# A change to a kernel

A Trainium2 kernel in Tile for eight cores. Each change is traced through the code before it is run; then its result is given, and at the end why.

## The inputs

From the reference program:

~~~python
D_MODEL = 2048
BATCH = 1
SEQ = 256
DEPTH = 2
CTX_LEN = 256
GRID_W = 64
Q_BLOCK = 128
ROPE_THETA = 10000.0
EPS = 1e-6
GQA_HEADS = 8
GQA_KV_HEADS = 2
GQA_GROUP = GQA_HEADS // GQA_KV_HEADS
GQA_HEAD_DIM = 128
GQA_WIDTH = GQA_HEADS * GQA_HEAD_DIM
MLA_HEADS = 8
MLA_NOPE_DIM = 128
MLA_ROPE_DIM = 64
MLA_QK_DIM = MLA_NOPE_DIM + MLA_ROPE_DIM
MLA_V_DIM = 128
MLA_Q_RANK = 512
MLA_KV_RANK = 512
MLA_WIDTH = MLA_HEADS * MLA_V_DIM
D_MIX = GQA_WIDTH + MLA_WIDTH
IN_SIZES = (GQA_WIDTH, GQA_KV_HEADS * GQA_HEAD_DIM, GQA_KV_HEADS * GQA_HEAD_DIM, GQA_WIDTH,
            MLA_Q_RANK, MLA_KV_RANK, MLA_ROPE_DIM, MLA_WIDTH)
D_IN = GQA_WIDTH + 2 * GQA_KV_HEADS * GQA_HEAD_DIM + GQA_WIDTH + MLA_Q_RANK + MLA_KV_RANK + MLA_ROPE_DIM + MLA_WIDTH
kernel_name = "hybrid_gqa_mla_prefix_dit"
_drawn_inputs = setup_float32
def setup_float32(seed: int = 0) -> dict:
    key = jax.random.key(0)
    ks = jax.random.split(key, 16)
    f = jnp.float32
    nrm = lambda k, shape, s: jax.random.normal(k, shape, f) * s
    return {
        "x": nrm(ks[0], (BATCH, SEQ, D_MODEL), 1.0),
        "c": nrm(ks[1], (BATCH, D_MODEL), 1.0),
        "ctx": nrm(ks[2], (BATCH, CTX_LEN, D_MODEL), 1.0),
        "c_ctx": nrm(ks[3], (D_MODEL,), 1.0),
        "w_ada": nrm(ks[4], (DEPTH, D_MODEL, 3 * D_MODEL), 0.5 * D_MODEL ** -0.5),
        "b_ada": nrm(ks[5], (DEPTH, 3 * D_MODEL), 0.01),
        "norm_g": 1.0 + nrm(ks[6], (DEPTH, D_MODEL), 0.02),
        "w_in": nrm(ks[7], (DEPTH, D_MODEL, D_IN), D_MODEL ** -0.5),
        "q_gain": 1.0 + nrm(ks[8], (DEPTH, GQA_HEAD_DIM), 0.02),
        "k_gain": 1.0 + nrm(ks[9], (DEPTH, GQA_HEAD_DIM), 0.02),
        "cq_gain": 1.0 + nrm(ks[10], (DEPTH, MLA_Q_RANK), 0.02),
        "ckv_gain": 1.0 + nrm(ks[11], (DEPTH, MLA_KV_RANK), 0.02),
        "w_uq": nrm(ks[12], (DEPTH, MLA_Q_RANK, MLA_HEADS * MLA_QK_DIM), MLA_Q_RANK ** -0.5),
        "w_ukv": nrm(ks[13], (DEPTH, MLA_KV_RANK, MLA_HEADS * (MLA_NOPE_DIM + MLA_V_DIM)), MLA_KV_RANK ** -0.5),
        "w_out": nrm(ks[14], (DEPTH, D_MIX, D_MODEL), D_MIX ** -0.5),
        "final_g": 1.0 + nrm(ks[15], (D_MODEL,), 0.02),
    }
def setup_float32(seed=0):
    import zlib
    import numpy as np
    out = dict(_drawn_inputs(seed))
    spreads = {}
    factors = {'ctx': 3.851,
     'b_ada': 8.0,
     'norm_g': 8.0,
     'q_gain': 8.0,
     'k_gain': 8.0,
     'cq_gain': 8.0,
     'ckv_gain': 8.0,
     'w_uq': 3.664,
     'final_g': 2.746}
    for name, (base, spread) in spreads.items():
        noise = np.random.default_rng([zlib.crc32(name.encode()), seed]).standard_normal(out[name].shape)
        drawn = base * np.exp(spread * noise) if base else spread * noise
        out[name] = __import__('jax').numpy.asarray(drawn.astype(out[name].dtype))
    for name, factor in factors.items():
        out[name] = (out[name] * factor).astype(out[name].dtype)
    return out
def setup_inputs():
    return {k: jnp.asarray(v).astype(jnp.bfloat16) for k, v in setup_float32(0).items()}
~~~

## The kernel

This version passes the check below. Parts that the changes do not touch are left out, as marked.

~~~python
from contextlib import ExitStack
import numpy as np
import concourse.bass as bass
from concourse import mybir
F32 = mybir.dt.float32
F32R = mybir.dt.float32r
F16 = mybir.dt.float16
BF16 = mybir.dt.bfloat16
AF = mybir.ActivationFunctionType
ALU = mybir.AluOpType
AX = mybir.AxisListType
D = 2048
# ... lines 13 to 36 left out
def kernel(tc, ins, outs):
    nc = tc.nc
    out = outs[0]
    V, S, PE, G = nc.vector, nc.scalar, nc.tensor, nc.gpsimd
    pid = nc.partition_id()
    half = pid // 4
    with ExitStack() as es:
# ... lines 44 to 46 left out
        wk = es.enter_context(tc.sbuf_pool(name="wk", bufs=1))
        sm = es.enter_context(tc.sbuf_pool(name="sm", bufs=4))
        pmm = es.enter_context(tc.psum_pool(name="pmm", bufs=2))
        pss = es.enter_context(tc.psum_pool(name="pss", bufs=3))
        pat = es.enter_context(tc.psum_pool(name="pat", bufs=2))
        pbs = es.enter_context(tc.psum_pool(name="pbs", bufs=1))
        def mmp(shape, name="mm"):
            return pmm.tile(shape, F32, name=name, tag="mm")
        def ssp(shape, name="ss"):
            return pss.tile(shape, F32, name=name, tag="ss")
        def atp(shape, name="at"):
            return pat.tile(shape, F32, name=name, tag="at")
# ... lines 59 to 73 left out
        def send(pairs):
            sem = next(sems)
            tot = 0
            for dst, src, pat_ in pairs:
                tot += cc.remote_dma_broadcast_einops(dst, src, remote_sem=sem, repeat=pat_)
# ... lines 79 to 83 left out
        S.dma_start(out=c_sb[:, 0, :], in_=ins["c_ctx"][:].rearrange("(p k) -> p k", k=16))
        S.dma_start(out=c_sb[:, 1, :], in_=ins["c"][0, :].rearrange("(p k) -> p k", k=16))
# ... lines 86 to 122 left out
        def load_x(t):
            src = ins["ctx"][0, t * 128:(t + 1) * 128, :] if t < 2 else ins["x"][0, (t - 2) * 128:(t - 1) * 128, :]
# ... lines 125 to 127 left out
        S.dma_start(out=row2[0:6, :], in_=ins["b_ada"][:, :].rearrange("l (s c) -> (l s) c", s=3)[:, bass.ds(pid * 256, 256)])
        S.dma_start(out=row2[6:8, :], in_=ins["norm_g"][:, bass.ds(pid * 256, 256)])
        S.dma_start(out=row2[8:9, :], in_=ins["final_g"][bass.ds(pid * 256, 256)].rearrange("(o d) -> o d", o=1))
# ... lines 131 to 135 left out
        gates = {"src": None}
        def gate(t):
            if gates["src"] is not None:
                G.tensor_copy(t[0:1, 0, 0:1], gates["src"])
# ... lines 140 to 154 left out
        def load_win(l, names, d):
            wr = ins["w_in"][l, :, :].rearrange("(k p) n -> p k n", p=128)
            shapes = {
                "c": (OFF_C + pid * 128, 128),
                "kv": (OFF_KV + (pid % 4) * 128, 128),
                "kr": (OFF_KR, 64),
                "q": (OFF_Q + pid * 128, 128),
                "g": (OFF_G + pid * 128, 128),
                "m": (OFF_M + pid * 128, 128),
            }
            for nm in names:
                off, n = shapes[nm]
                t = gate(wpool.tile([128, 16, n], BF16, name=f"w{nm}{l}", tag=f"w{nm}"))
                nc.sync.dma_start(out=t[:], in_=wr[:, :, bass.ds(off, n)] if nm != "kr" else wr[:, :, off:off + n])
                d[nm] = t
            return d
# ... lines 171 to 183 left out
        wada0 = load_ada(0, (1,), {})
        load_ada(0, (0,), wada0)
        ident = const.tile([128, 128], BF16, name="ident")
        V.tensor_copy(ident[:], identf)
        ident16 = const.tile([128, 128], F16, name="ident16")
        V.tensor_copy(ident16[:], identf)
        onesb = const.tile([128, 128], BF16, name="onesb")
        V.memset(onesb[:], 1.0)
        onesf = const.tile([128, 128], F32, name="onesf")
        V.memset(onesf[:], 1.0)
        onesr = const.tile([128, 128], F32R, name="onesr")
        V.tensor_copy(onesr[:], onesf[:])
        onesD = const.tile([8, 128], F32R, name="onesD")
        V.tensor_scalar(onesD[:], onesf[0:8, :], 1.0 / D, None, op0=ALU.mult)
# ... lines 198 to 201 left out
        for h_ in range(2):
            G.tensor_copy(swap[:, h_ * 64:(h_ + 1) * 64], identf[:, (1 - h_) * 64:(2 - h_) * 64])
            G.tensor_copy(swap64t[:, h_ * 32:(h_ + 1) * 32], identf[0:64, (1 - h_) * 32:(2 - h_) * 32])
# ... lines 205 to 221 left out
        S.activation(sil[:, 0, :], cflat, AF.Exp, scale=-1.0)
        S.activation(sil[:, 0, :], sil[:, 0, :], AF.Ln, bias=onesf[:, 0:1])
        S.activation(sil[:, 1, :], sil[:, 0, :], AF.Exp, scale=-1.0)
# ... lines 225 to 227 left out
        V.tensor_copy(sce[:, :, 0, :], sv)
        V.tensor_tensor(sce[:, :, 1, :], sv, sce[:, :, 0, :], op=ALU.subtract)
        col2 = const.tile([128, 2, 9], F32, name="col2")
        def col2_mm():
            colp = atp([128, 64], "colp")
            for b in range(2):
                PE.matmul(colp[:, b * 9:(b + 1) * 9], row2[:, b * 128:(b + 1) * 128], ident[0:9, 0:9], start=True, stop=True)
            V.tensor_copy(col2[:], colp[:, 0:18].rearrange("p (b n) -> p b n", b=2))
            V.tensor_scalar(col2[:, :, 1:6:3], col2[:, :, 1:6:3], 1.0, None, op0=ALU.add)
        sce_t = {"t": sce}
        gbc = const.tile([128, 2, 256], F32, name="gbc")
# ... lines 239 to 247 stand in the diff
            for b in range(2):
                for k in range(16):
                    w_ = ws[s][:, k, :] if s < 2 else ws[s][k // 8][:, k % 8, :]
                    PE.matmul(ps[:, b, :], w_[:, b * 128:(b + 1) * 128], sce_t["t"][:, k, :, :].rearrange("p h j -> p (h j)"), start=(k == 0), stop=(k == 15))
            sb = sm.tile([128, 2, 4], F32, name="adas", tag="adas")
            V.tensor_copy(sb[:], ps[:])
            return sb
        s_own = [None, None]
        def ada_sc(l, ws):
            msg = msg0 if l == 0 else const.tile([128, 2, 2, 2], F32, name=f"ada_msg{l}")
            for s, o in ((0, 1), (1, 0)):
                p = ada_part(s, ws)
                for b in range(2):
                    V.scalar_tensor_tensor(msg[:, b, o, :], p[:, b, 0:2], col2[:, b, l * 3 + s:l * 3 + s + 1], p[:, b, 2:4], op0=ALU.add, op1=ALU.add)
                    if s == 1:
                        V.tensor_scalar(msg[:, b, o, :], msg[:, b, o, :], col2[:, b, 6 + l:7 + l], None, op0=ALU.mult)
            s_own[l] = msg
            send([(ada_all[l][:], msg[:].rearrange("p b s j -> p (b s j)"), "R p f -> S p R f")])
        def ada_gate(l, ws):
            t = const.tile([128, 2, 2], F32, name=f"gate{l}")
            p = ada_part(2, ws)
            for b in range(2):
                V.scalar_tensor_tensor(t[:, b, :], p[:, b, 0:2], col2[:, b, l * 3 + 2:l * 3 + 3], p[:, b, 2:4], op0=ALU.add, op1=ALU.add)
            return t
        msg0 = const.tile([128, 2, 2, 2], F32, name="ada_msg0")
        s_own[0] = msg0
        gates["src"] = None
# ... lines 275 to 277 left out
        def shift_cols(l, late=None):
# ... lines 279 to 283 left out
            V.tensor_tensor(t[:, :, 1, :], a, t[:, :, 0, :], op=ALU.subtract)
            return t
        def rstd_into(r, ps, scale=1.0, pw=-0.5):
            S.activation(r, ps, AF.Ln, scale=scale, bias=epst[:])
            S.activation(r, r, AF.Exp, scale=pw)
        rbc = big.tile([128, 2, 256], F32, name="rbc")
        rflat = rbc[:].rearrange("p j f -> p (j f)")
        xlo = big.tile([128, 2, 16, 256], BF16, name="xlo", tag="xlo")
        h16 = xlo[:].bitcast(F16)
        def xt(t, eng):
            j, tt = t // 2, t % 2
            for k4 in range(4):
                ps = (mmp if k4 % 2 else ssp)([128, 4, 128], "xtp")
                for kk in range(4):
                    k = k4 * 4 + kk
                    PE.matmul(ps[:, kk, :], x_t[t][:, k * 128:(k + 1) * 128], ident[:], start=True, stop=True)
                dst = xlo[:, j, k4 * 4:k4 * 4 + 4, tt * 128:(tt + 1) * 128]
                (S.copy if eng[k4] == "S" else V.tensor_copy)(dst, ps[:])
        ssq = const.tile([128, 4], F32, name="ssq")
        ssqs = [ssq[:, t:t + 1] for t in range(4)]
        def rows_stat(t):
            junk = y_all[t // 2][t % 2][:].rearrange("p k f -> p (k f)")
            S.activation(junk, x_t[t][:], AF.Square, accum_out=ssqs[t])
# ... lines 307 to 312 stand in the diff
        win0 = load_win(0, ("c", "q", "kv", "kr"), {})
        krtab = np.zeros((64, 8, 2, 64), np.float32)
        krtab[:, 0:4, 0] = 1.0
        for r in range(4):
            krtab[:, 4 + r, 0] = c64[:, r * 64:(r + 1) * 64]
            krtab[:, 4 + r, 1] = s64[:, r * 64:(r + 1) * 64]
        krt = const.tile([64, 2, 64], F32, name="krt")
        nc.sync.dma_start(out=krt[:], in_=nc.inline_tensor(krtab, name="krtab_d")[:, bass.ds(pid, 1), :, :].squeeze(1))
        load_win(0, ("g",), win0)
        gates["src"] = None
        load_ada(1, (1,), wada1)
# ... lines 324 to 326 left out
        G.tensor_tensor(asp[:, 1], asp[:, 0], a0[:, :, 0, :], op=ALU.subtract)
        G.tensor_tensor(asp[:, 2], asp[:, 0], asp[:, 1], op=ALU.subtract)
        G.tensor_tensor(asp[:, 3], a0[:, :, 0, :], asp[:, 2], op=ALU.subtract)
        def hk(E, k):
            for s_, dst in ((2, lambda k: h_full[:, :, k, :]), (3, hlo)):
                for j in range(2):
                    o, i, c_ = dst(k)[:, j, :], xlo[:, j, k, :], asp[:, s_, k, j:j + 1]
                    if E is S:
                        S.activation(o, i, AF.Copy, scale=c_)
# ... lines 336 to 338 left out
        def hlo(k):
            i = k // 4
            if i not in hls:
                hls[i] = big.tile([128, 2, 4, 256], F16, name=f"hl{i}", tag=f"x_t{i}")
            return hls[i][:, :, k % 4, :]
        def h16k(E, k):
            for j in range(2):
                o, i, c_ = h16[:, j, k, :], xlo[:, j, k, :], a0[:, k, 0, j:j + 1]
                if E is S:
                    S.activation(o, i, AF.Copy, scale=c_)
                else:
                    E.tensor_scalar(o, i, c_, None, op0=ALU.mult)
        def rstd_dg(ts):
            for t in ts:
                dg = wk.tile([128, 128], F32, name="dg", tag="f1k", bufs=4)
                V.tensor_scalar(dg[:], identf, ssqs[t], None, op0=ALU.mult)
                dgs[t] = dg
        def rstd_mm(ts):
            if "rp" not in hold:
                hold["rp"] = atp([128, 512], "rxp")
            for t in ts:
                PE.matmul(hold["rp"][:, t * 128:(t + 1) * 128], onesf[:], dgs[t][:], start=True, stop=True)
        dgs = {}
        hold = {}
# ... lines 363 to 366 left out
        G.tensor_scalar(cose[:], cos128, 1.0, flag[:, 2:3], op0=ALU.subtract, op1=ALU.mult)
        col1 = const.tile([128, 24], F32, name="col1")
        def col1_mm():
            colq = atp([128, 24], "colq")
            PE.matmul(colq[:, 0:20], row1[:], ident[0:20, 0:20], start=True, stop=True)
            V.tensor_copy(col1[:, 0:20], colq[:, 0:20])
            PE.matmul(colq[:, 20:24], swap128, col1[:, 0:4], start=True, stop=True)
            V.tensor_copy(col1[:, 20:24], colq[:, 20:24])
            V.tensor_scalar(kg[:], col1[:, 2:4], 1.0, flag[:, 1:2], op0=ALU.subtract, op1=ALU.mult)
            V.tensor_scalar(kg[:], kg[:], 1.0, None, op0=ALU.add)
        def make_tabs(l):
            qt = const.tile([128, 2, 256], F32, name=f"qtab{l}", tag="qtab")
            kt = const.tile([128, 2, 256], F32, name=f"ktab{l}", tag="ktab")
            cg = const.tile([128, 1], F32, name=f"cgain{l}")
            V.tensor_copy(cg[:], col1[:, bass.ds(pid + half * 4 + (4 + 4 * l), 1)])
            E = G if l == 0 else V
            E.tensor_scalar(kt[:, 0, :], cose[:], 1.0, kg[:, l:l + 1], op0=ALU.add, op1=ALU.mult)
# ... lines 384 to 391 left out
        def biases(bsum, win, shf, pb, names):
            ids = []
            for nm in names:
# ... lines 395 to 397 left out
                for k in range(KT):
                    PE.matmul(pb[:m, i, :], win[nm][:, k, :m], shf[:, k, :, :].rearrange("p h j -> p (h j)"), start=(k == 0), stop=(k == KT - 1))
            for m, lo_, hi_ in ((128, 0, 2), (64, 2, 3), (128, 3, 6)):
                g_ = [i for i in ids if lo_ <= i < hi_]
                if not g_:
                    continue
                lo_, hi_ = g_[0], g_[-1] + 1
                braw = sm.tile([128, 6, 4], F32, name="braw", tag="braw", bufs=2)
                V.tensor_copy(braw[:m, lo_:hi_, :], pb[:m, lo_:hi_, :])
                V.tensor_tensor(bsum[:m, lo_:hi_, :], braw[:m, lo_:hi_, 0:2], braw[:m, lo_:hi_, 2:4], op=ALU.add)
        win1 = {}
        bsum0 = const.tile([128, 6, 2], F32, name="bsum0")
        bsum1 = const.tile([128, 6, 2], F32, name="bsum1")
        xT = big.tile([128, 2, 512], F32, name="xT")
        xn = big.tile([128, 2, 256], F32, name="xn")
# ... lines 413 to 418 left out
        class Layer:
            def __init__(L, l, win, bsum, tabs):
                L.l, L.win, L.bsum = l, win, bsum
                L.qtab, L.ktab, L.cgain = tabs
                L.lo = 0 if l == 0 else 256
                L.nq = 512 - L.lo
                L.hl = l == 0
                L.nhl = 2 if L.hl else 1
                L.tok_q = lambda h, k: h[:, l:2, k, :]
                L.cm = wk.tile([128, 2, 512], F16, name="cm", tag="cm")
                L.gs = {}
                L.PT = {}
                L.ym = [[wk.tile([128, 256], F16, name=f"ym{j}{hd}", tag=f"ym{j}{hd}") for hd in range(2)] for j in range(2)]
            def buf(L, i):
                if L.hl:
                    return h_full[:].bitcast(F32).rearrange("p j k f -> p (j k f)")[:, i * 512:(i + 1) * 512]
                if "scr" not in hold:
                    hold["scr"] = big.tile([128, 8, 512], F32, name="scr", tag="xlo")
                return hold["scr"][:, i, :]
            def gemm(L, ps, nm, tok, src, ks=range(KT), first=True, last=True):
                m = 64 if nm == "kr" else 128
                for k in ks:
                    PE.matmul(ps, L.win[nm][:, k, :m], tok(src, k), start=(first and k == 0), stop=(last and k == KT - 1))
            def gate_mm(L, nm, ks):
                if nm not in L.gs:
                    L.gs[nm] = (mmp if nm == "m" else ssp)([128, 512], "gp")
                L.gemm(jv(L.gs[nm][:, :L.nq]), nm, L.tok_q, h16 if L.hl else h_full, ks)
            def gate_pre(L, nm, b0):
                V.tensor_tensor(L.buf(b0)[:, L.lo:], L.gs[nm][:, :L.nq], rflat[:, L.lo:], op=ALU.mult)
            def gate_neg(L, nm="gm"):
                if "nb" not in L.__dict__:
                    L.nb = sm.tile([128, 2, 2], F32, name="gnb", tag="gnb", bufs=1)
                for n_ in nm:
                    i = "gm".index(n_)
                    V.tensor_scalar(L.nb[:, i, :], L.bsum[:, 4 + i, :], -1.0, None, op0=ALU.mult)
            def gate_act1(L, nm, b0, b1):
                gu, ge = L.buf(b0), L.buf(b1)
                for j in range(L.l, 2):
                    js = slice(j * 256, (j + 1) * 256)
                    S.activation(ge[:, js], gu[:, js], AF.Exp, scale=-1.0, bias=L.nb[:, "gm".index(nm), j:j + 1])
            def gate_act2(L, nm, b0, b1):
                ge = L.buf(b1)
                S.activation(ge[:, L.lo:], ge[:, L.lo:], AF.Ln, bias=onesf[:, 0:1])
                S.activation(ge[:, L.lo:], ge[:, L.lo:], AF.Exp, scale=-1.0)
            def gate_fin(L, nm, b0, b1):
                t = wk.tile([128, 512], F16, name="gs" + nm, tag="gs" + nm)
                for j in range(L.l, 2):
# ... lines 466 to 489 stand in the diff
                csr = wk.tile([1, 512], F32R, name="csr", tag="f2k", bufs=4)
                S.copy(csr[:], csp[0:1, :])
                send([
                    (c_all[:, :, 0:L.nhl, :], L.cm[:, 0:L.nhl, :], "R p h f -> S p R h f"),
                    (cs_all[:], csr[:], "R p f -> S (R p) f"),
                ])
            def kv_evac1(L):
                ku = L.ku = wk.tile([128, 256], F32 if L.hl else F32R, name="ku", tag="f1k" if L.hl else "f1kr", bufs=4 if L.hl else 2)
                V.tensor_tensor(ku[:], L.kvp[:], rbc[:, bass.ds(half, 1), :].squeeze(1), op=ALU.mult)
                V.tensor_scalar(ku[:], ku[:], L.bsum[:, 1, bass.ds(half, 1)], None, op0=ALU.add)
                L.ksq = wk.tile([128, 256], F32R, name="ksq", tag="f1kr", bufs=2)
                S.activation(L.ksq[:], ku[:], AF.Square)
                kru = L.kru = wk.tile([128, 64], F32, name="kru", tag="kru")
                V.tensor_tensor(kru[:64, :], L.krp[:64, :], rflat[:64, bass.ds(pid * 64, 64)], op=ALU.mult)
                V.tensor_scalar(kru[:64, :], kru[:64, :], L.bsum[:64, 2, bass.ds(half, 1)], None, op0=ALU.add)
            def kv_mid(L):
                L.kst = atp([128, 256], "kst")
                PE.matmul(L.kst[:], onesr[:], L.ksq[:], start=True, stop=True)
                L.krot = atp([128, 320], "krot")
                PE.matmul(L.krot[:, 0:256], swap128 if L.hl else swr[:], L.ku[:], start=True, stop=True)
                PE.matmul(L.krot[:64, 256:320], swap64, L.kru[:64, :], start=True, stop=True)
            def kv_evac2(L):
                ku, kru = L.ku, L.kru
                krs = wk.tile([128, 256], F32, name="krs", tag="f1k", bufs=4)
                rstd_into(krs[:], L.kst[:], scale=1.0 / 128, pw=flag[:, 0:1])
                V.tensor_tensor(ku[:], ku[:], L.ktab[:, 0, :], op=ALU.mult)
                kt2 = wk.tile([128, 256], F32, name="kt2", tag="f1k", bufs=4)
                V.tensor_tensor(kt2[:], L.krot[:, 0:256], L.ktab[:, 1, :], op=ALU.mult)
                V.tensor_tensor(ku[:], ku[:], kt2[:], op=ALU.add)
                krt2 = wk.tile([128, 64], F32, name="krt2", tag="krt2")
                V.tensor_tensor(kru[:64, :], kru[:64, :], krt[:, 0, :], op=ALU.mult)
                V.tensor_tensor(krt2[:64, :], L.krot[:64, 256:320], krt[:, 1, :], op=ALU.mult)
                if L.hl:
                    V.tensor_tensor(ku[:], ku[:], krs[:], op=ALU.mult)
                    S.copy(kvm[:, 0, 0:256], ku[:])
                    V.tensor_tensor(kru[:64, :], kru[:64, :], krt2[:64, :], op=ALU.add)
                    S.copy(kvm[:64, 0, 256:320], kru[:64, :])
                    V.tensor_tensor(kvm[:, 1, 0:256], ku[:], kvm[:, 0, 0:256], op=ALU.subtract)
                    V.tensor_tensor(kvm[:64, 1, 256:320], kru[:64, :], kvm[:64, 0, 256:320], op=ALU.subtract)
                else:
                    V.tensor_tensor(kvm[:64, 0, 256:320], kru[:64, :], krt2[:64, :], op=ALU.add)
                    V.tensor_tensor(kvm[:, 0, 0:256], ku[:], krs[:], op=ALU.mult)
                send([(kv_all[:, :, 0:L.nhl, :], kvm[:, 0:L.nhl, :], "R p h f -> S p R h f")])
            def q_evac1(L):
# ... lines 534 to 536 left out
                V.tensor_tensor(qu[:, lo:], L.qp[:, :L.nq], rflat[:, lo:], op=ALU.mult)
                for j in range(L.l, 2):
                    V.tensor_scalar(qu[:, j * 256:(j + 1) * 256], qu[:, j * 256:(j + 1) * 256], L.bsum[:, 3, j:j + 1], None, op0=ALU.add)
                L.qsq = wk.tile([128, 512], F32R, name="qsq", tag="f2k", bufs=4)
                S.activation(L.qsq[:, lo:], qu[:, lo:], AF.Square)
                L.qT = wk.tile([128, 2, 512], F16, name="qT", tag="qT")
                if L.hl:
                    S.activation(L.qT[:, 0, 0:256], qu[:, 0:256], AF.Copy, scale=col1[:, 0:1])
                    V.scalar_tensor_tensor(L.qT[:, 1, 0:256], qu[:, 0:256], col1[:, 0:1], L.qT[:, 0, 0:256], op0=ALU.mult, op1=ALU.subtract)
            def q_mid(L):
                L.stp = atp([128, 4, 2], "stp")
                for t in range(L.lo // 128, 4):
                    PE.matmul(L.stp[:, t, :], L.qsq[:, t * 128:(t + 1) * 128], onesr[:, 0:2], start=True, stop=True)
                L.qrot = atp([128, 256], "rot")
                PE.matmul(L.qrot[:], swap128, L.qu[:, 256:512], start=True, stop=True)
            def q_evac2(L):
                t0 = L.lo // 128
                L.sq = sm.tile([128, 4, 1], F32, name="sq", tag="sq", bufs=1)
                S.activation(L.sq[:, t0:, :], L.stp[:, t0:, 0:1], AF.Ln, scale=1.0 / 128, bias=epst[:])
                S.activation(L.sq[:, t0:, :], L.sq[:, t0:, :], AF.Exp, scale=-0.5)
                L.rope(L.qT[:, :, 256:512], L.qu[:, 256:512], L.qrot[:], 128, L.qtab[:, 0, :], L.qtab[:, 1, :])
                V.tensor_scalar(L.sq[:, t0:, :], L.sq[:, t0:, :], 128 ** -0.5, None, op0=ALU.mult)
            def rope(L, dst, src, rp, n, cosT, sinT):
                t2 = wk.tile([128, 256], F32, name="rt2", tag="f1k", bufs=4)
                V.tensor_tensor(src, src, cosT, op=ALU.mult)
# ... lines 562 to 581 left out
            def v_copy(L):
                L.vraw = wk.tile([128, 2, 256], F16, name="vraw", tag="vraw")
                V.tensor_copy(L.vraw[:], kvv[:, bass.ds(half + 2, 1), :, 0, 0:256].squeeze(1))
# ... lines 585 to 597 left out
            def kn_mm(L):
                L.knp = mmp([128, 512], "knp")
                L.up(L.knp[:], lambda kk: L.wukv[:, kk, 0:128], 4, 0)
            def kn_evac(L):
                L.kn = wk.tile([128, 2, 512], F16, name="kn", tag="kn")
                if L.hl:
                    L.knf = L.buf(2)
                    V.tensor_tensor(L.knf, L.knp[:], L.rckv, op=ALU.mult)
                    S.copy(L.kn[:, 0, :], L.knf)
                else:
                    V.tensor_tensor(L.kn[:, 0, :], L.knp[:], L.rckv, op=ALU.mult)
            def kn_lo(L):
                G.tensor_tensor(L.kn[:, 1, :], L.knf, L.kn[:, 0, :], op=ALU.subtract)
            def qr_mm(L):
                L.qrp = pbs.tile([128, 512], F32, name="qrp", tag="pb")
                L.up(L.qrp[:64, :L.nq], lambda kk: L.wuq[:, kk, 128:192], 0, L.lo)
            def qr_evac(L):
                L.qr0 = L.buf(3)
                L.qr = wk.tile([64, 2, 512], F16, name="qr", tag="qr")
                S.copy(L.qr0[:64, L.lo:], L.qrp[:64, :L.nq])
            def qn_mm(L, part):
                if part[0] == 0:
                    L.qnp = mmp([128, 512], "qnp")
                L.up(L.qnp[:, :L.nq], lambda kk: L.wuq[:, kk, 0:128], 0, L.lo, part)
            def qn_evac(L):
                L.qn = wk.tile([128, 2, 512], F16, name="qn", tag="cm")
                S.copy(L.qn[:, 0, L.lo:], L.qnp[:, :L.nq])
                if L.hl:
                    V.tensor_tensor(L.qn[:, 1, L.lo:], L.qnp[:, :L.nq], L.qn[:, 0, L.lo:], op=ALU.subtract)
            def qr_mid(L):
                L.rrot = mmp([128, 256], "rot")
                PE.matmul(L.rrot[:64, :], swap64, L.qr0[:64, 256:512], start=True, stop=True)
            def qr_rope(L):
                if L.hl:
                    S.copy(L.qr[:, 0, 0:256], L.qr0[:64, 0:256])
                    V.tensor_tensor(L.qr[:, 1, 0:256], L.qr0[:64, 0:256], L.qr[:, 0, 0:256], op=ALU.subtract)
                L.rope(L.qr[:, :, 256:512], L.qr0[:64, 256:512], L.rrot[:64, :], 64, cos64, sin64)
            def vm_mm(L):
                L.vmp = pbs.tile([128, 4, 128], F32, name="vmp", tag="pb")
                for t in range(4):
                    for kk in range(4):
                        PE.matmul(L.vmp[:, t, :], c_all[:, 4 + kk, 0, t * 128:(t + 1) * 128], L.wukv[:, kk, 128:256], start=(kk == 0), stop=(kk == 3))
            def vm_evac(L):
                L.vm = wk.tile([128, 4, 128], F16, name="vm", tag="vm")
                V.tensor_tensor(L.vm[:], L.vmp[:], L.scq[:, :, 1:2].to_broadcast([128, 4, 128]), op=ALU.mult)
        class Unit:
# ... lines 644 to 647 left out
            def score(u):
                L = u.L
                u.sp = ssp([128, 2, 256], "sp")
                sp, na, ts_ = u.sp, u.nb // 2, slice(u.t * 128, (u.t + 1) * 128)
                items = []
                for a, b in ((0, 0), (1, 0), (0, 1)) if L.hl else ((0, 0),):
                    if u.hd == 0:
                        items.append((sp[:, :na, :], L.qT[:, a, ts_], kvv[:, bass.ds(half, 1), 0:na, b, 0:256].squeeze(1)))
                    else:
                        items.append((sp[:, :na, :].rearrange("p a f -> p (a f)"), L.qn[:, a, ts_], L.kn[:, b, :256 * na]))
                        items.append((sp[:, :na, :].rearrange("p a (r f) -> p (a r) f", f=64), L.qr[:, a, ts_], kv_all[:64, 0:4 * na, b, 256:320]))
                for i, (o, w, m) in enumerate(items):
                    PE.matmul(o, w, m, start=(i == 0), stop=(i == len(items) - 1))
            def soft(u):
                L = u.L
                sp = u.sp[:].rearrange("p a f -> p (a f)")[:, :u.nkv]
                sc = L.sq[:, u.t, :] if u.hd == 0 else L.sqm[:, u.t, :]
                nm = sm.tile([128, 1], F32, name="nm", tag="nm")
                V.tensor_reduce(nm[:], sp, axis=AX.X, op=ALU.max, negate=True)
                nbias = sm.tile([128, 1], F32, name="nbias", tag="nbias")
                V.tensor_tensor(nbias[:], nm[:], sc, op=ALU.mult)
                u.P = wk.tile([128, 512], F16, name="P", tag="P", bufs=3)
                u.sume = sm.tile([128, 1], F32, name="sume", tag="sume")
                S.activation(u.P[:, :u.nkv], sp, AF.Exp, scale=sc, bias=nbias[:], accum_out=u.sume[:])
            def norm(u):
                ri = sm.tile([128, 1], F32, name="ri", tag="ri")
                V.reciprocal(ri[:], u.sume[:])
                u.dgp = wk.tile([128, 128], F16, name="dgp", tag="dgp", bufs=2)
                V.tensor_scalar(u.dgp[:], ident16[:], ri[:], None, op0=ALU.mult)
            def trans(u):
                u.ptp = atp([128, 4, 128], "ptp")
                for b in range(u.nb):
                    PE.matmul(u.ptp[:, b, :], u.P[:, b * 128:(b + 1) * 128], u.dgp[:], start=True, stop=True)
            def pcopy(u, E=None):
                key = (u.hd, u.j)
                if u.tt == 0:
                    u.L.PT[key] = wk.tile([128, 4, 256], F16, name="PT", tag="PT", bufs=2)
                dst = u.L.PT[key][:, :u.nb, u.tt * 128:(u.tt + 1) * 128]
                (V.tensor_copy if (u.tt == 0 or E is V) else S.copy)(dst, u.ptp[:, :u.nb, :])
            def av(u):
                L = u.L
                PT, vv = L.PT[(u.hd, u.j)], L.vg if u.hd == 0 else L.vm
                u.op = atp([128, 256], "op")
                for b in range(u.nb):
                    PE.matmul(u.op[:], vv[:, b, :], PT[:, b, :], start=(b == 0), stop=(b == u.nb - 1))
            def out(u):
                y = u.L.ym[u.j][u.hd]
                V.tensor_tensor(y[:], u.op[:], u.L.gs["gm"[u.hd]][:, u.j * 256:(u.j + 1) * 256], op=ALU.mult)
                send([(y_all[u.j][u.hd][:], y[:], "R p f -> S p R f")])
        def xop():
            for b in range(2):
                ps = mmp([128, 512], "xop")
                for t in range(4):
                    PE.matmul(ps[:, t * 128:(t + 1) * 128], xo[:, t, b * 128:(b + 1) * 128], ident[:], start=True, stop=True)
                S.copy(xT[:, b, :], ps[:])
        def outp(hd, j, b):
            ps = mmp([128, 256], "wop")
            for r in range(8):
                PE.matmul(ps[:], hold["wout0"][hd][:, r, b * 128:(b + 1) * 128], y_all[j][hd][:, r, :], start=(r == 0), stop=(r == 7))
            xs_ = xT[:, b, j * 256:(j + 1) * 256]
            V.scalar_tensor_tensor(xs_, ps[:], hold["gate0"][:, b, j:j + 1], xs_, op0=ALU.mult, op1=ALU.add)
            return xs_
        def loads_mla0():
            gates["src"] = L.cm[0:1, 1, 511:512]
            L.wuq, L.wukv = load_mla(0)
            gates["src"] = None
        def loads0():
            gates["src"] = kvm[0:1, 1, 256:257]
            load_win(0, ("m",), win0)
            gates["src"] = None
            nc.sync.dma_start(out=xo[:, 0:2, :], in_=ins["ctx"][0, :, :].rearrange("(t p) d -> p t d", p=128)[:, :, bass.ds(pid * 256, 256)])
            nc.sync.dma_start(out=xo[:, 2:4, :], in_=ins["x"][0, :, :].rearrange("(t p) d -> p t d", p=128)[:, :, bass.ds(pid * 256, 256)])
            load_ada(0, (2,), wada0)
            load_ada(1, (0,), wada1)
            hold["wout0"] = load_wout(0)
            load_win(1, ("c", "kv", "kr", "q"), win1)
# ... lines 724 to 734 stand in the diff
            gates["src"] = kvm[0:1, 0, 0:1]
            gates["src"] = None
            hold["wout1"] = load_wout(1)
        col1_mm()
        tabs0 = make_tabs(0)
        xt(1, "VVVS")
        rows_stat(1)
        shf0 = const.tile([128, 16, 2, 2], F16, name="shf0")
        S.copy(shf0[:, :, 0, :], a0[:, :, 1, :])
        xt(2, "VSVS")
        xt(3, "VSVS")
# ... lines 746 to 750 left out
        cp = mmp([128, 512], "cp")
        qp = ssp([128, 512], "qp")
        def gk(ps, nm, tok, ks):
            m = 64 if nm == "kr" else 128
            for k in ks:
                for src in (h_full[:, :, k, :], hlo(k)):
                    n_ = cnt.get(nm, 0)
                    cnt[nm] = n_ + 1
                    PE.matmul(ps, win0[nm][:, k, :m], tok(src), start=(n_ == 0), stop=(n_ == 31))
        def gc(*ks):
            gk(jv(cp[:]), "c", lambda h: h, ks)
# ... lines 762 to 764 left out
        pb = pbs.tile([128, 6, 4], F32, name="pb", tag="pb")
# ... lines 766 to 769 left out
        V.tensor_tensor(shf0[:, :, 1, :], a0[:, :, 1, :], shf0[:, :, 0, :], op=ALU.subtract)
# ... lines 771 to 781 left out
        rstd_into(rflat, hold["rp"][:], scale=1.0 / D)
# ... lines 783 to 792 left out
        biases(bsum0, win0, shf0, pb, ("c",))
# ... lines 794 to 798 left out
        L = Layer(0, win0, bsum0, tabs0)
        L.cp, L.qp = cp, qp
        L.kvp = mmp([128, 256], "kvp")
        L.krp = ssp([128, 64], "krp")
        L.c_evac1()
# ... lines 804 to 814 left out
        L.kv_evac1()
        gq(6, 7, 8, 9, 10)
        L.kv_mid()
# ... lines 818 to 822 left out
        biases(bsum0, win0, shf0, pb, ("q", "g"))
        L.q_evac1()
        L.gate_mm("g", range(10))
        L.gate_neg("g")
        L.q_mid()
        L.gate_mm("g", range(10, 16))
        L.q_evac2()
        L.gate_pre("g", 4)
        U = [Unit(L, hd, j, tt) for hd in range(2) for j in range(2) for tt in range(2)]
        L.v_copy()
        U[0].score()
        U[1].score()
        U[0].soft()
        L.kn_mm()
        U[1].soft()
        L.v_mm()
        U[0].norm()
        U[0].trans()
        U[1].norm()
        U[2].score()
        U[1].trans()
        U[0].pcopy()
        U[2].soft()
        U[1].pcopy()
        biases(bsum0, win0, shf0, pb, ("m",))
        L.kn_evac()
        U[3].score()
        L.qr_mm()
        U[2].norm()
        U[3].soft()
        U[2].trans()
        L.qr_evac()
        L.qn_mm((0, 1))
        U[2].pcopy()
        U[3].norm()
        L.gate_act1("g", 4, 5)
        U[3].trans()
        L.kn_lo()
        L.qn_evac()
        L.qr_mid()
        U[3].pcopy()
        L.qr_rope()
        L.gate_act2("g", 4, 5)
        L.gate_neg("m")
        L.vm_mm()
        L.gate_fin("g", 4, 5)
        L.gate_mm("m", range(0, 8))
        U[1].av()
        U[1].out()
        U[3].av()
        U[3].out()
        loads_a(L.ym[1][0][0:1, 0:1])
        L.gate_mm("m", range(8, 16))
        L.gate_pre("m", 6)
        L.vm_evac()
        L.gate_act1("m", 6, 7)
        U[4].score()
        U[4].soft()
        U[5].score()
        L.gate_act2("m", 6, 7)
        U[5].soft()
# ... lines 884 to 911 stand in the diff
        outp(0, 1, 1)
        xm = [wk.tile([128, 2, 256], F16, name="xm", tag=("vraw", "vg")[j]) for j in range(2)]
        xq = {}
        def xo1(j, b):
            xs_ = outp(1, j, b)
            xq[j, b] = wk.tile([128, 256], BF16, name="xq", tag="xq", bufs=2)
            S.activation(xq[j, b][:], xs_, AF.Square)
            V.tensor_scalar(xm[j][:, b, :], xs_, s_own[1][:, b, 0, j:j + 1], None, op0=ALU.mult)
        def xsend(j):
            xsp = atp([128, 256], "xsp")
            for b in range(2):
                PE.matmul(xsp[0:1, :], onesb[:, 0:1], xq[j, b][:], start=(b == 0), stop=(b == 1))
            xr = wk.tile([1, 256], F32R, name="xr", tag="f1kr", bufs=2)
            V.tensor_copy(xr[:], xsp[0:1, :])
            send([
                (x_all[j], xm[j][:].rearrange("p b f -> p (b f)"), "R p f -> S p R f"),
                (xs_all[j][:], xr[:], "R p f -> S (R p) f"),
            ])
        xo1(0, 0)
        xo1(0, 1)
        xsend(0)
        xo1(1, 0)
        xo1(1, 1)
        xsend(1)
# ... lines 936 to 949 stand in the diff
            rp = atp([128, 256], "rxp")
            PE.matmul(rp[:], onesD[:], xs_all[j][:], start=True, stop=True)
            rstd_into(rbc[:, j, :], rp[:])
# ... lines 953 to 970 stand in the diff
        L.q_evac1()
        L.gate_mm("g", range(16))
        L.q_mid()
        L.gate_neg()
        L.q_evac2()
# ... lines 976 to 1027 stand in the diff
            for r in range(8):
                PE.matmul(ps[:], y_all[1][hd][:, r, tt * 128:(tt + 1) * 128], wout1[hd][:, r, :], start=(r == 0), stop=(r == 7))
            tmp = wk.tile([128, 256], F32, name="ftmp", tag="f1k", bufs=4)
            V.tensor_tensor(tmp[:], ps[:], gbc[:, 0, :], op=ALU.mult)
            V.tensor_tensor(xn[:, tt, :], tmp[:], xn[:, tt, :], op=ALU.add)
        fout(0, 0)
        fout(0, 1)
        for tt in range(2):
            fout(1, tt)
            tmp = xn[:, tt, :]
            fst = sm.tile([128, 1], F32, name="fst", tag="fst")
            fj = wk.tile([128, 256], BF16, name="fj", tag="xq", bufs=2)
            S.activation(fj[:], tmp, AF.Square, accum_out=fst[:])
            fm = wk.tile([128, 256], F16, name="fm", tag=("vraw", "vg")[tt])
            V.tensor_tensor(fm[:], tmp, gbc[:, 1, :], op=ALU.mult)
            send([
                (f_all[tt], fm[:], "R p f -> S p R f"),
                (fs_all[tt][:], fst[:], "R p f -> S p R f"),
            ])
        for tt in range(2):
            fs = sm.tile([128, 1], F32, name="fsum", tag="fsum")
            V.tensor_reduce(fs[:], fs_all[tt][:].rearrange("p r o -> p (r o)"), axis=AX.X, op=ALU.add)
            rstd_into(fs[:], fs[:], scale=1.0 / D)
            ot = big.tile([128, D], BF16, name="ot", tag=f"x_t{tt}")
            ov = ot[:].rearrange("p (r f) -> p r f", r=8)
            V.tensor_scalar(ov[:, 0:5, :], f_all[tt][:, 0:5, :], fs[:], None, op0=ALU.mult)
            S.activation(ov[:, 5:8, :], f_all[tt][:, 5:8, :], AF.Copy, scale=fs[:])
            nc.sync.dma_start(out=out[0, tt * 128:(tt + 1) * 128, :], in_=ot[:])
        ms.__exit__(None, None, None)
~~~

## The check

Each version is built for the chip and then run in the instruction-level simulator with its race detector on. The run must end, and the outputs must be finite and agree with the reference within bounds. A version can fail by a data race, a semaphore race, a deadlock, NaN or inf, wrong values, a read of memory that it has not written, or a refusal by the build. The simulator fills memory that was never written with NaN and refuses most reads of bytes that still belong to an earlier tile. Tile gives a tile its slot at its first write; tiles of one tag take their slots in the order in which the code first writes them, while other ready work may be reordered; a deadlock over slots is found when the kernel is built. The race detector takes semaphore waits and drains, with what follows from them, as order. Queue order serves between TensorE's matmuls and transposes, except in the row-tile case below; on another engine it does not order a compute instruction's write after an earlier compute instruction's read, whatever the distance. It also counts as data races, when nothing orders them, two engines on one PSUM bank and 32-partition quadrant, reads included; two matmuls from different row tiles of one tiling mode into one bank and quadrant; and two Pool instructions in which different Q7 cores both read or both write the same 16 partitions, the cores being counted from each operand's start partition. A wait on an engine's compute instruction covers its earlier compute instructions. Most reads of SBUF or PSUM bytes last written under another tensor's name are refused, padding included.

## Change 1, to the kernel above

~~~diff
--- before.py
+++ after.py
@@ -239,9 +239,9 @@
         def bcast(i, col):
             gbp = atp([128, 256], "gbp")
             for b in range(2):
-                dgg = wk.tile([128, 128], F32, name="dgg", tag="f1k", bufs=4)
+                dgg = wk.tile([128, 128], F32R, name="dgg", tag="f1kr", bufs=2)
                 V.tensor_scalar(dgg[:], identf, col(b), None, op0=ALU.mult)
-                PE.matmul(gbp[:, b * 128:(b + 1) * 128], onesf[:], dgg[:], start=True, stop=True)
+                PE.matmul(gbp[:, b * 128:(b + 1) * 128], onesr[:], dgg[:], start=True, stop=True)
             V.tensor_copy(gbc[:, i, :], gbp[:])
         def ada_part(s, ws):
             ps = atp([128, 2, 4], "adap")
@@ -307,6 +307,7 @@
         xt(0, "VSVS")
         rows_stat(0)
         col2_mm()
+        bcast(1, lambda b: col2[:, b, 8:9])
         ada_sc(0, wada0)
         gates["src"] = s_own[0][0:1, 1, 0, 1:2]
         wada1 = {}
@@ -466,24 +467,33 @@
                     js = slice(j * 256, (j + 1) * 256)
                     V.scalar_tensor_tensor(t[:, js], L.buf(b0)[:, js], L.bsum[:, 4 + "gm".index(nm), j:j + 1], L.buf(b1)[:, js], op0=ALU.add, op1=ALU.mult)
                 L.gs[nm] = t
-            def c_evac1(L):
+            def c_pre(L):
                 L.U = wk.tile([128, 512], F32, name="U", tag="f2k", bufs=4)
-                bcg = sm.tile([128, 2], F32, name="bcg", tag="bcg", bufs=1)
-                V.tensor_scalar(bcg[:], L.bsum[:, 0, :], L.cgain[:], None, op0=ALU.mult)
-                V.tensor_tensor(L.U[:], L.cp[:], rflat, op=ALU.mult)
                 L.csq = wk.tile([128, 512], F32R, name="csq", tag="f2k", bufs=4)
-                for j in range(2):
-                    js = slice(j * 256, (j + 1) * 256)
-                    S.activation(L.cm[:, 0, js], L.U[:, js], AF.Identity, scale=L.cgain[:], bias=bcg[:, j:j + 1])
+                L.bcg = sm.tile([128, 2], F32, name="bcg", tag="bcg", bufs=1)
+                V.tensor_scalar(L.bcg[:], L.bsum[:, 0, :], L.cgain[:], None, op0=ALU.mult)
+            def c_evacj(L, j):
+                js = slice(j * 256, (j + 1) * 256)
+                V.tensor_tensor(L.U[:, js], L.cp[:, js], rflat[:, js], op=ALU.mult)
+                S.activation(L.cm[:, 0, js], L.U[:, js], AF.Identity, scale=L.cgain[:], bias=L.bcg[:, j:j + 1])
+            def c_sq(L):
                 for j in range(2):
                     js = slice(j * 256, (j + 1) * 256)
                     S.activation(L.csq[:, js], L.U[:, js], AF.Square, bias=L.bsum[:, 0, j:j + 1])
-                if L.hl:
-                    for j in range(2):
-                        js = slice(j * 256, (j + 1) * 256)
-                        lo_ = wk.tile([128, 256], F32, name="clo", tag="f1k", bufs=4)
-                        V.tensor_scalar(lo_[:], L.U[:, js], L.cgain[:], bcg[:, j:j + 1], op0=ALU.mult, op1=ALU.add)
-                        V.tensor_tensor(L.cm[:, 1, js], lo_[:], L.cm[:, 0, js], op=ALU.subtract)
+            def c_lo(L):
+                for j in range(2):
+                    js = slice(j * 256, (j + 1) * 256)
+                    lo_ = wk.tile([128, 256], F32, name="clo", tag="f1k", bufs=4)
+                    V.tensor_scalar(lo_[:], L.U[:, js], L.cgain[:], L.bcg[:, j:j + 1], op0=ALU.mult, op1=ALU.add)
+                    V.tensor_tensor(L.cm[:, 1, js], lo_[:], L.cm[:, 0, js], op=ALU.subtract)
+            def c_evac1(L):
+                L.c_pre()
+                V.tensor_tensor(L.U[:], L.cp[:], rflat, op=ALU.mult)
+                for j in range(2):
+                    js = slice(j * 256, (j + 1) * 256)
+                    S.activation(L.cm[:, 0, js], L.U[:, js], AF.Identity, scale=L.cgain[:], bias=L.bcg[:, j:j + 1])
+                L.c_sq()
+                L.c_lo()
             def c_send(L):
                 csp = atp([128, 512], "csp")
                 PE.matmul(csp[0:1, :], onesr[:, 0:1], L.csq[:], start=True, stop=True)
@@ -724,11 +734,7 @@
         def loads_a(src):
             gates["src"] = src
             hold["mla1"] = load_mla(1)
-            load_win(1, ("g",), win1)
-            gates["src"] = None
-        def loads_b(src):
-            gates["src"] = src
-            load_win(1, ("m",), win1)
+            load_win(1, ("g", "m"), win1)
             load_ada(1, (2,), wada1)
             gates["src"] = None
         def loads2():
@@ -884,28 +890,27 @@
         U[6].score()
         U[4].norm()
         U[4].trans()
+        L.gate_fin("m", 6, 7)
         U[6].soft()
         U[4].pcopy()
         U[7].score()
         U[5].norm()
         U[5].trans()
+        U[5].pcopy()
+        U[6].norm()
         U[7].soft()
-        U[5].pcopy()
-        hold["gate0"] = ada_gate(0, wada0)
-        U[6].norm()
         U[6].trans()
-        L.gate_fin("m", 6, 7)
         U[5].av()
         U[6].pcopy()
         U[5].out()
-        xop()
         U[7].norm()
         U[7].trans()
-        outp(0, 0, 0)
         U[7].pcopy(V)
         U[7].av()
         U[7].out()
-        loads_b(L.ym[1][1][0:1, 0:1])
+        xop()
+        hold["gate0"] = ada_gate(0, wada0)
+        outp(0, 0, 0)
         outp(0, 0, 1)
         ada_sc(1, wada1)
         outp(0, 1, 0)
@@ -936,14 +941,13 @@
         shf1 = shift_cols(1)
         pb = pbs.tile([128, 6, 4], F32, name="pb", tag="pb")
         biases(bsum1, win1, shf1, pb, ("c", "kv", "kr", "q", "g", "m"))
-        bcast(1, lambda b: col2[:, b, 8:9])
         gate1 = ada_gate(1, wada1)
-        bcast(0, lambda b: gate1[:, b, 1:2])
-        for tt in range(2):
-            ps = mmp([128, 2, 128], "xnp")
-            for b in range(2):
-                PE.transpose(ps[:, b, :], xT[:, b, 256 + tt * 128:256 + (tt + 1) * 128], identf)
-            V.tensor_copy(xn[:, tt, :], ps[:].rearrange("p b f -> p (b f)"))
+        def xnt():
+            for tt in range(2):
+                ps = mmp([128, 2, 128], "xnp")
+                for b in range(2):
+                    PE.transpose(ps[:, b, :], xT[:, b, 256 + tt * 128:256 + (tt + 1) * 128], identf)
+                V.tensor_copy(xn[:, tt, :], ps[:].rearrange("p b f -> p (b f)"))
         L = Layer(1, win1, bsum1, make_tabs(1))
         L.wuq, L.wukv = hold["mla1"]
         def rx(j):
@@ -953,18 +957,21 @@
         L.cp = mmp([128, 512], "cp")
         L.kvp = mmp([128, 256], "kvp")
         L.krp = ssp([128, 64], "krp")
+        L.c_pre()
         rx(0)
         L.gemm(L.cp[:, 0:256], "c", lambda h, k: h[:, 0, k, :], h_full)
         rx(1)
+        L.c_evacj(0)
         L.gemm(L.cp[:, 256:512], "c", lambda h, k: h[:, 1, k, :], h_full)
+        L.c_evacj(1)
         L.gemm(L.kvp[:], "kv", tok_kv, h_full)
         L.gemm(L.krp[:64, :], "kr", tok_kr, h_full)
-        L.c_evac1()
+        L.kv_evac1()
+        L.c_sq()
         L.qp = ssp([128, 512], "qp")
         L.gemm(jv(L.qp[:, :256]), "q", L.tok_q, h_full, ks=range(0, 8))
-        L.kv_evac1()
+        L.kv_mid()
         L.c_send()
-        L.kv_mid()
         L.gemm(jv(L.qp[:, :256]), "q", L.tok_q, h_full, ks=range(8, 16))
         L.kv_evac2()
         loads2()
@@ -976,52 +983,55 @@
         L.gate_pre("g", 4)
         L.stats()
         L.stats2()
-        L.kn_mm()
-        L.qr_mm()
-        L.gate_act1("g", 4, 5)
-        L.gate_act2("g", 4, 5)
-        L.kn_evac()
-        L.qn_mm((0, 1))
-        L.qr_evac()
-        L.qn_evac()
         A = [Unit(L, 0, 1, tt) for tt in range(2)]
         M = [Unit(L, 1, 1, tt) for tt in range(2)]
-        L.v_copy()
         A[0].score()
         A[1].score()
+        L.v_copy()
         A[0].soft()
-        L.qr_mid()
+        L.kn_mm()
+        A[1].soft()
         L.v_mm()
-        L.vm_mm()
-        A[1].soft()
-        L.qr_rope()
+        L.qr_mm()
         A[0].norm()
+        L.kn_evac()
         A[0].trans()
-        M[0].score()
+        L.qr_evac()
+        L.qn_mm((0, 1))
         A[1].norm()
         A[0].pcopy()
         A[1].trans()
+        L.qr_mid()
+        A[1].pcopy()
+        L.gate_act1("g", 4, 5)
+        L.qn_evac()
+        L.qr_rope()
+        L.gate_act2("g", 4, 5)
+        A[1].av()
+        L.gate_mm("m", range(0, 8))
+        L.gate_fin("g", 4, 5)
+        M[0].score()
+        A[1].out()
         M[0].soft()
-        A[1].pcopy()
-        L.gate_fin("g", 4, 5)
         M[1].score()
-        A[1].av()
-        L.vm_evac()
-        A[1].out()
+        L.vm_mm()
+        L.gate_mm("m", range(8, 16))
         M[1].soft()
         M[0].norm()
+        L.gate_pre("m", 6)
         M[0].trans()
-        L.gate_mm("m", range(16))
+        L.vm_evac()
+        L.gate_act1("m", 6, 7)
         M[1].norm()
         M[0].pcopy()
         M[1].trans()
         M[1].pcopy()
-        L.gate_pre("m", 6)
-        L.gate_act1("m", 6, 7)
         L.gate_act2("m", 6, 7)
         L.gate_fin("m", 6, 7)
         M[1].av()
         M[1].out()
+        bcast(0, lambda b: gate1[:, b, 1:2])
+        xnt()
         wout1 = hold["wout1"]
         def fout(hd, tt):
             ps = mmp([128, 256], "fop")
~~~

### Trace

1. The hunks in order.
 - `bcast`: `dgg` becomes F32R under `f1kr` (2 slots), multiplied with `onesr`.
 - `bcast(1, ...)` is added after `col2_mm()`; it touches `pat`, `f1kr` and `gbc[:,1]`.
 - `c_evac1` is split into `c_pre`, `c_evacj`, `c_sq` and `c_lo` (`f2k`, `bcg`, `f1k`).
 - `loads_b` is folded into `loads_a`, so the calls that load `wm` and the third ada weights come earlier.
 - Layer 0 tail: `gate_fin("m")`, pcopy, norm, `xop` and `ada_gate(0)` move.
 - Layer 1 head: `bcast(1)` goes, `bcast(0)` and the transposes (`xnt`) move to the end.
 - Layer 1 projections: half-wise `c_evacj`, with `kv_evac1` and `kv_mid` before `c_send`.
 - Layer 1 attention is reordered over `mm`, `ss`, `at` and `pb`.

2. `bcast` operands. Is `onesr` with an F32R `dgg` legal and already written? `onesr` is filled by `V.tensor_copy(onesr[:], onesf[:])` long before. The call `PE.matmul(L.kst[:], onesr[:], L.ksq[:])` has the same dtypes, 128 stationary columns and fp32 PSUM output. `dgg` is written whole, 128 columns x 4 = 512 B in a 1 KiB slot, by VectorE under its own name. Columns 0:128 and then 128:256 each use `start=True`; the Trainium skill's PSUM page says that clears bits over the bank, not data, so the first half survives. Values: `final_g` was cast to bf16, so little can be lost; `gate1` passes through a reduced-precision product once. Both stay near the reference.

3. Early `bcast(1)`. Who writes `col2[:, b, 8:9]`? `col2_mm` copies all 18 columns, and `row2[8:9]` is loaded from `final_g`. The add of 1 hits `1:6:3`, that is 1 and 4, not 8. `gbc[:,1]` is next read in `fm` at the end, and the only other `bcast` writes `gbc[:,0]`. Nothing in between overwrites it.

4. `f1kr` order, two slots: dgg, dgg, layer 0 `ksq`, `xr`, `xr`, layer 1 `ku`, `ksq`, dgg, dgg. The final dgg pair needs `ku` released (last read in `kv_evac2`) and `ksq` (read by `kst`). Both precede `bcast(0)` and neither depends on it. Closed.

5. Layer 0 `c_evac1`. `c_pre` makes U, csq and bcg; U is written, then `cm` half 0, then csq by `c_sq`, then `c_lo`. The first writes in `f2k` keep the order U, csq, csr. `c_lo` lost its `if L.hl`, but `c_evac1` is now called by layer 0 alone; layer 1 calls `c_pre`, `c_evacj` and `c_sq`. `cm[:,1]` is unwritten in layer 1 and its send takes `0:L.nhl`, one plane.

6. Half-wise `c_evacj`. `cp` is 512 fp32, exactly one bank. Does VectorE read `L.cp[:, 0:256]` while TensorE writes columns 256:512? The code traces `c_evacj(0)` before the second gemm and after the first. Tile keeps dependences by bank between two engines on one tensor, so the second gemm's k=0 waits for the read and `c_evacj(1)` waits for k=15. The k=0 `start=True` clears only bits, and the first half's sums were complete. `rflat[:, 0:256]` was written by `rx(0)`, the second half by `rx(1)`, each before its use. `bcg` has one slot, and layer 0's copy was last read in its own `c_lo`.

7. `kv_mid` ahead of `c_send`. `pat` has two slots: kst takes one, krot the other, and csp is third. csp waits for kst or krot, whose readers stand in `kv_evac2`, written after `S.copy(csr[:], csp[0:1, :])`. Is that a cycle? The readers are `rstd_into(krs, kst)` and the `krot` products; by data they need `ku`, `kru`, `ktab`, `krt` and `f1k` slots, none derived from csp or csr. Only ScalarE code order could close the loop, and Tile lets ready work pass a copy whose matmul has no slot. The kst reads go ahead, csp gets the slot, and csr follows. `kt2` and `krs` need two of four `f1k` slots, all free by then. The q gemm in `ss` is independent as well. No data cycle is found.

8. `loads_a`. The new `wm` tile is called while `gate_mm("m", range(8, 16))` on `win0["m"]` is still to come. With one slot, could the load overwrite weights in use? A tile's release depends on all its accessors, so the gate write and the DMA wait for k=15. Those matmuls need h16, win0 and a `mm` slot, not the new tile. Similarly the ada third may reuse the slots of `wada0`'s third, read by `ada_gate(0)`, now after `xop()`. The tag lines are left out; the load order among themselves (mla, g, m, ada, wout1) is unchanged. Even if Pool and SP sat waiting there, `ada_gate(0)` precedes the first `outp`, so it needs no received y, only `at` slots freed by VectorE and ScalarE reads. No loop.

9. Layer 0 tail. `gate_fin("m")` follows `gate_act2("m")` and precedes `U[5].out()`, which needs `gs["m"]`. P slots (3): U7 takes U4's after `U[4].trans`. dgp (2): U6 takes U4's. PT: U4 and U5 share key (1,0), U6 and U7 key (1,1). `at` order: ptp4, ptp5, ptp6, op5, ptp7, op7, adap, each freed by a traced copy or product. `gate0` and `xT` are both set before `outp(0,0,0)`. The order of `send` calls, hence of `sems`, stays U5, U7, ada 1.

10. Layer 1 attention. `kn_mm`, `qr_mm` and `qn_mm` follow `stats2`; `v_copy` precedes `v_mm`. `pb` (1 slot): biases, qrp, vmp; `qr_evac` reads qrp before `vm_mm`. `mm`: knp, qnp, rrot, then gs m; `kn_evac`, `qn_evac` and `qr_rope` free them. The inside of `v_mm` is left out, but its place after `kn_mm` and the second soft is as in layer 0. `M[0].score` reads qn, kn and qr, written by `qn_evac`, `kn_evac` and `qr_rope`, all earlier. `A[1].out()` comes after `gate_fin("g")`, so it reads the SBUF gate. Gate m: k 0..7, then 8..15, then `gate_pre("m")`, act1, act2, fin, `M[1].out()`. `vm_evac` precedes `M[1].av`. The send order c, kv, A, M is unchanged.

11. `xnt` and `bcast(0)`. `xT` is last changed in `outp` in layer 0, so the later transposes read the same bytes. xn is written whole and gbc[:,0] filled before `fout(0, 0)`. xnp takes `mm` slots freed by `gate_pre("m")` and earlier readers.

12. Weighing. The riskiest accesses are the VectorE read of half of `cp`'s bank beside TensorE, closed by Tile's bank-level dependence, and csp as third tile in two `at` slots, closed by kst's readers not depending on csp. The unseen weight tags leave some doubt, as does the scheduler's handling of that third tile. No printed line yields a fault, so a pass is expected, with a slot deadlock the main alternative.

Verdict before the run: it passes the check (chance of passing: 80 in 100).

### Result

The version deadlocked.

~~~text
concourse.bass_interp.DeadlockException: Deadlock detected!
Tile csp_1806 (needed by I-1807, InstMatmult from kernel.py::499) is waiting for a slot of tag 'at' of pool 'pat' (bufs=2); all of that tag's slots are held by krot_1803, kst_1801.
If the tiles on a line above must be live at the same time, raise bufs= for their tag or give some of them another tag.
Core 0, ins I-1809, InstTensorCopy from kernel.py::501 deadlocked waiting for instruction I-1807, InstMatmult from kernel.py::499 to complete in instruction I-1809
Core 0, ins I-1811, InstRemoteDMABroadcastHostgenTriggerAnt from kernel.py::78 deadlocked waiting for instruction I-1809, InstTensorCopy from kernel.py::501 to complete in instruction I-1811
Core 0, ins I-1812, InstRemoteWaitInc from kernel.py::79 deadlocked waiting for instruction I-1811, InstRemoteDMABroadcastHostgenTriggerAnt from kernel.py::78 to complete in instruction I-1812
Core 0, ins I-1813, InstMatmult from kernel.py::442 deadlocked waiting for instruction I-1807, InstMatmult from kernel.py::499 to start in instruction I-1813
Core 0, ins I-1814, InstMatmult from kernel.py::442 deadlocked waiting for instruction I-1813, InstMatmult from kernel.py::442 to start in instruction I-1814
Core 0, ins I-1815, InstMatmult from kernel.py::442 deadlocked waiting for instruction I-1814, InstMatmult from kernel.py::442 to start in instruction I-1815
Core 0, ins I-1819, InstMatmult from kernel.py::442 de
~~~

## Trying a fix

The message says csp, written by the matmul at 499, has no `at` slot because kst and krot hold both. Line 501 is `S.copy(csr[:], csp[0:1, :])`, 78 and 79 lie in `send`, and 442 is the q gemm queued behind 499; the rest is cut. Change 1 put `kv_mid` before `c_send`. So kst and krot fill `pat`, and their only readers, in `kv_evac2`, come after csp, csr and the second q gemm. Step 7 assumed that those readers would pass the blocked work; the run shows that neither slot was freed. A third tile must find an earlier one whose readers are already traced. Calling `c_send` first supplies this, since csr reads csp before `kv_mid`. A third buffer would need another PSUM bank, and all eight are taken.

~~~diff
--- before.py
+++ after.py
@@ -971,6 +971,6 @@
         L.qp = ssp([128, 512], "qp")
         L.gemm(jv(L.qp[:, :256]), "q", L.tok_q, h_full, ks=range(0, 8))
+        L.c_send()
         L.kv_mid()
-        L.c_send()
         L.gemm(jv(L.qp[:, :256]), "q", L.tok_q, h_full, ks=range(8, 16))
         L.kv_evac2()
~~~

The `at` order becomes csp, kst, krot: csp needs an rxp slot already read by `rx`, and krot can take csp's after the csr copy. `c_evacj`, `kv_evac1` and `c_sq` still write their results beforehand, and the send order stays c, kv. Counting the other printed `at`, `mm`, `ss` and `pb` sequences finds no third live tile without traced readers. The remaining risk is a later fault in the reordered attention or a left-out tag. Chance of passing: 82 in 100.

The patched version passed the check.

The run confirms that `csp` before `kst` and `krot` ends the deadlock and that no second fault hid behind it; the patched version was not run on a chip. It cures the fault, giving up only the early `kv_mid`. "A third tile must find an earlier one whose readers are already traced" is too strict: ready work may be reordered. Calling `c_send` after `kv_evac2` would also free the slots first, but it changes the send order and is untested.

## Why change 1 failed

The case turns on two rules of the check: a tile gets its slot at its first write, and tiles of one tag are first written in code order.

What the tries leave open is why neither slot came free. The likely closure is on ScalarE: the `Ln` that reads `kst` is written after `S.copy(csr[:], csp[0:1, :])` and is held behind it. That `Ln` is also the first write of `krs`. `kt2`, which takes the product of `krot[:, 0:256]`, shares the tag `f1k`, so it must be first written after `krs`. Both slots then rest on one stalled ScalarE copy. The message names no blocked reader, so this order on ScalarE is inferred.

Before the change `c_send` came first in layer 1. `csp` had its reader written before `kst` and `krot` were, and `krot`, then third, could take the slot that the copy to `csr` released.

On a chip. The build stops while the instructions are being ordered, so no program exists and nothing reaches a chip.

The trace in hindsight. Step 7 found the right place and closed it wrongly. It relied on "Tile lets ready work pass a copy whose matmul has no slot". The check's text says only that ready work may be reordered; it does not promise that a later reader passes a stalled instruction on its engine. The remark that the q gemm is independent holds by data only, since its second half stands behind the csp matmul in TensorE's queue.

The step also called the `f1k` slots "all free by then". Free slots do not lift the order of first writes within the tag, and that order ties the reader of `krot[:, 0:256]` to the reader of `kst`. Asking, for each `at` tile, whether its last reader precedes the third first write would have shown both unreleased at `csp`. In the patched version the same question finds the reader of `csp` written before `krot`.

Step 12 repeats the closure as one of its two named grounds for a pass, though it names a slot deadlock as the main alternative. Steps 6 and 9, on the shared bank of `cp` and on the `at` order of layer 0, hold.

To carry over. When a reorder puts a third tile of a two-slot tag before the code that reads the first two, do not count on later readers being scheduled past the stalled user. Check which engine issues those readers, and whether their own destination tiles must be first written in the order of a shared tag.
